# Deferring the last FFN activation spills from the up-projection into the down-projection loop

A Trainium2 kernel in Tile, reviewed for correctness before it was run.

## The reference

~~~python
import jax
import jax.numpy as jnp
from jax import lax
import numpy as np
D_MODEL = 1024
BATCH = 1
SEQ = 1024
DEPTH = 1
SSM_WIDTH = D_MODEL // 2
SSM_GROUP = 16
SSM_GROUPS = SSM_WIDTH // SSM_GROUP
SSM_STATE = 64
DT_MIN = 1e-3
DT_MAX = 1e-1
CONV_CH = D_MODEL // 2
CONV_K = 3
HEAD_DIM = 64
N_HEADS = (D_MODEL // 2) // HEAD_DIM
N_KV_HEADS = 2
GQA = N_HEADS // N_KV_HEADS
ATTN_WIDTH = N_HEADS * HEAD_DIM
KV_WIDTH = N_KV_HEADS * HEAD_DIM
CMP_BLOCK = 32
SEL_BLOCK = 64
N_SELECT = 16
WINDOW = 512
CMP_HIDDEN = 256
Q_CHUNK = 64
FORCE_SCORE = 1e4
NSA_BRANCHES = 3
MIX_BRANCHES = 3
D_FF = -(-8 * D_MODEL // (3 * 256)) * 256
RMS_EPS = 1e-6
IN_WIDTH = SSM_WIDTH + 3 * CONV_CH + ATTN_WIDTH + 6 * KV_WIDTH + N_HEADS * NSA_BRANCHES + MIX_BRANCHES * D_MODEL
kernel_name = 'hybrid_s5_conv_nsa_gated_trunk'
def rms_norm(x, g):
    xf = x.astype(jnp.float32)
    y = xf * lax.rsqrt(jnp.mean(xf * xf, axis=-1, keepdims=True) + RMS_EPS)
    return (y * g.astype(jnp.float32)).astype(x.dtype)
def masked_softmax(s, mask):
    s = jnp.where(mask, s, -jnp.inf)
    m = jnp.max(s, axis=-1, keepdims=True)
    m = jnp.where(jnp.isfinite(m), m, 0.0)
    e = jnp.exp(s - m)
    return e / jnp.maximum(jnp.sum(e, axis=-1, keepdims=True), 1e-30)
def split_projection(z):
    sizes = ([SSM_WIDTH, CONV_CH, CONV_CH, CONV_CH, ATTN_WIDTH] + [KV_WIDTH] * 6
             + [N_HEADS * NSA_BRANCHES, MIX_BRANCHES * D_MODEL])
    return jnp.split(z, np.cumsum(sizes)[:-1].tolist(), axis=-1)
def s5_mixer(u, lam_re, lam_im, b_re, b_im, c_re, c_im, d_skip, log_dt, w_glu):
    bsz, seq, _ = u.shape
    f32 = jnp.float32
    uf = u.astype(f32).reshape(bsz, seq, SSM_GROUPS, SSM_GROUP)
    lam = lax.complex(lam_re.astype(f32), lam_im.astype(f32))
    dt = jnp.exp(log_dt.astype(f32))[:, None]
    lam_bar = jnp.exp(lam * dt)
    b = lax.complex(b_re.astype(f32), b_im.astype(f32))
    b_bar = ((lam_bar - 1.0) / lam)[..., None] * b
    c = lax.complex(c_re.astype(f32), c_im.astype(f32))
    bu = jnp.einsum('bsgh,gph->bsgp', uf.astype(jnp.complex64), b_bar)
    a = jnp.broadcast_to(lam_bar, bu.shape)
    def combine(left, right):
        a_l, b_l = left
        a_r, b_r = right
        return a_r * a_l, a_r * b_l + b_r
    _, states = lax.associative_scan(combine, (a, bu), axis=1)
    y = jnp.einsum('bsgp,ghp->bsgh', states, c).real + d_skip.astype(f32).reshape(SSM_GROUPS, SSM_GROUP) * uf
    y = jax.nn.gelu(y.reshape(bsz, seq, SSM_WIDTH)).astype(u.dtype)
    y_lin, y_gate = jnp.split(y @ w_glu, 2, axis=-1)
    return y_lin * jax.nn.sigmoid(y_gate)
def short_conv_mixer(xin, gate_b, gate_c, conv_w, w_out):
    z = gate_c * xin
    z = lax.conv_general_dilated(z, conv_w[:, None, :], window_strides=(1,), padding=[(CONV_K - 1, 0)],
                                 dimension_numbers=('NWC', 'WIO', 'NWC'), feature_group_count=CONV_CH)
    return (gate_b * z) @ w_out
def nsa_mixer(q, k_cmp, v_cmp, k_sel, v_sel, k_win, v_win, gate_logits,
              q_norm_g, k_norm_g, cmp_pe, cmp_w1, cmp_w2, w_o):
    bsz, seq, _ = q.shape
    f32 = jnp.float32
    scale = HEAD_DIM ** -0.5
    pos = jnp.arange(seq)
    def heads(t, n):
        return t.reshape(bsz, seq, n, HEAD_DIM)
    q = rms_norm(heads(q, N_HEADS), q_norm_g).reshape(bsz, seq, N_KV_HEADS, GQA, HEAD_DIM)
    n_cmp = seq // CMP_BLOCK
    def compress(t, which):
        blocks = heads(t, N_KV_HEADS).reshape(bsz, n_cmp, CMP_BLOCK, N_KV_HEADS, HEAD_DIM) + cmp_pe[which][:, None, :]
        blocks = blocks.transpose(0, 1, 3, 2, 4).reshape(bsz, n_cmp, N_KV_HEADS, CMP_BLOCK * HEAD_DIM)
        return jax.nn.gelu(blocks @ cmp_w1[which]) @ cmp_w2[which]
    kc = rms_norm(compress(k_cmp, 0), k_norm_g[0])
    vc = compress(v_cmp, 1)
    s = jnp.einsum('bqhgd,bchd->bhgqc', q, kc).astype(f32) * scale
    cmp_end = (jnp.arange(n_cmp) + 1) * CMP_BLOCK - 1
    p_cmp = masked_softmax(s, cmp_end[None, :] <= pos[:, None])
    o_cmp = jnp.einsum('bhgqc,bchd->bqhgd', p_cmp.astype(vc.dtype), vc)
    n_blocks = seq // SEL_BLOCK
    n_top = min(N_SELECT, n_blocks)
    imp = jnp.sum(p_cmp, axis=2).reshape(bsz, N_KV_HEADS, seq, n_blocks, SEL_BLOCK // CMP_BLOCK).sum(-1)
    blk = jnp.arange(n_blocks)[None, :]
    cur = (pos // SEL_BLOCK)[:, None]
    forced = (blk == 0) | (blk == cur) | (blk == cur - 1)
    visible = blk * SEL_BLOCK <= pos[:, None]
    imp = jnp.where(forced, FORCE_SCORE, jnp.where(visible, imp, -jnp.inf))
    _, sel_idx = lax.top_k(imp, n_top)
    ks_blocks = rms_norm(heads(k_sel, N_KV_HEADS), k_norm_g[1]).reshape(
        bsz, n_blocks, SEL_BLOCK, N_KV_HEADS, HEAD_DIM).transpose(0, 3, 1, 2, 4)
    vs_blocks = heads(v_sel, N_KV_HEADS).reshape(
        bsz, n_blocks, SEL_BLOCK, N_KV_HEADS, HEAD_DIM).transpose(0, 3, 1, 2, 4)
    pad = ((0, 0), (WINDOW, 0), (0, 0), (0, 0))
    kw_pad = jnp.pad(rms_norm(heads(k_win, N_KV_HEADS), k_norm_g[2]), pad)
    vw_pad = jnp.pad(heads(v_win, N_KV_HEADS), pad)
    b_ix = jnp.arange(bsz)[:, None, None, None]
    h_ix = jnp.arange(N_KV_HEADS)[None, :, None, None]
    n_sel_keys = n_top * SEL_BLOCK
    def query_chunk(c):
        start = c * Q_CHUNK
        t = start + jnp.arange(Q_CHUNK)
        qc = lax.dynamic_slice_in_dim(q, start, Q_CHUNK, axis=1)
        idx = lax.dynamic_slice_in_dim(sel_idx, start, Q_CHUNK, axis=2)
        kg = ks_blocks[b_ix, h_ix, idx].reshape(bsz, N_KV_HEADS, Q_CHUNK, n_sel_keys, HEAD_DIM)
        vg = vs_blocks[b_ix, h_ix, idx].reshape(bsz, N_KV_HEADS, Q_CHUNK, n_sel_keys, HEAD_DIM)
        key_pos = (idx[..., None] * SEL_BLOCK + jnp.arange(SEL_BLOCK)).reshape(bsz, N_KV_HEADS, Q_CHUNK, n_sel_keys)
        s_sel = jnp.einsum('bqhgd,bhqkd->bhgqk', qc, kg).astype(f32) * scale
        p_sel = masked_softmax(s_sel, (key_pos <= t[:, None])[:, :, None])
        o_sel = jnp.einsum('bhgqk,bhqkd->bqhgd', p_sel.astype(vg.dtype), vg)
        kwc = lax.dynamic_slice_in_dim(kw_pad, start, Q_CHUNK + WINDOW, axis=1)
        vwc = lax.dynamic_slice_in_dim(vw_pad, start, Q_CHUNK + WINDOW, axis=1)
        wpos = (start - WINDOW + jnp.arange(Q_CHUNK + WINDOW))[None, :]
        wmask = (wpos <= t[:, None]) & (wpos > t[:, None] - WINDOW) & (wpos >= 0)
        s_win = jnp.einsum('bqhgd,bkhd->bhgqk', qc, kwc).astype(f32) * scale
        p_win = masked_softmax(s_win, wmask)
        o_win = jnp.einsum('bhgqk,bkhd->bqhgd', p_win.astype(vwc.dtype), vwc)
        return o_sel, o_win
    o_sel, o_win = lax.map(query_chunk, jnp.arange(seq // Q_CHUNK))
    def unchunk(o):
        return jnp.moveaxis(o, 0, 1).reshape(bsz, seq, N_KV_HEADS, GQA, HEAD_DIM)
    g = jax.nn.sigmoid(gate_logits.astype(f32)).reshape(bsz, seq, N_KV_HEADS, GQA, NSA_BRANCHES).astype(q.dtype)
    o = g[..., 0:1] * o_cmp + g[..., 1:2] * unchunk(o_sel) + g[..., 2:3] * unchunk(o_win)
    return o.reshape(bsz, seq, ATTN_WIDTH) @ w_o
def setup_inputs(seed: int = 0) -> dict:
    key = jax.random.key(seed)
    ks = jax.random.split(key, 24)
    f32 = jnp.float32
    nl, G, P, H = DEPTH, SSM_GROUPS, SSM_STATE, SSM_GROUP
    def nrm(k, shape, scale):
        return scale * jax.random.normal(k, shape, f32)
    return {
        'x': nrm(ks[0], (BATCH, SEQ, D_MODEL), 1.0),
        'mix_norm_g': 1.0 + nrm(ks[1], (nl, D_MODEL), 0.02),
        'w_in': nrm(ks[2], (nl, D_MODEL, IN_WIDTH), D_MODEL ** -0.5),
        'ssm_lam_re': -0.5 + nrm(ks[3], (nl, G, P), 0.01),
        'ssm_lam_im': jnp.pi * jnp.arange(P, dtype=f32) + nrm(ks[4], (nl, G, P), 0.01),
        'ssm_b_re': nrm(ks[5], (nl, G, P, H), (2 * H) ** -0.5),
        'ssm_b_im': nrm(ks[6], (nl, G, P, H), (2 * H) ** -0.5),
        'ssm_c_re': nrm(ks[7], (nl, G, H, P), 0.5 ** 0.5),
        'ssm_c_im': nrm(ks[8], (nl, G, H, P), 0.5 ** 0.5),
        'ssm_d': nrm(ks[9], (nl, SSM_WIDTH), 1.0),
        'ssm_log_dt': jax.random.uniform(ks[10], (nl, G), f32, float(np.log(DT_MIN)), float(np.log(DT_MAX))),
        'ssm_w_glu': nrm(ks[11], (nl, SSM_WIDTH, 2 * D_MODEL), SSM_WIDTH ** -0.5),
        'conv_w': nrm(ks[12], (nl, CONV_K, CONV_CH), CONV_K ** -0.5),
        'conv_w_out': nrm(ks[13], (nl, CONV_CH, D_MODEL), CONV_CH ** -0.5),
        'q_norm_g': 1.0 + nrm(ks[14], (nl, HEAD_DIM), 0.02),
        'k_norm_g': 1.0 + nrm(ks[15], (nl, NSA_BRANCHES, HEAD_DIM), 0.02),
        'cmp_pe': nrm(ks[16], (nl, 2, CMP_BLOCK, HEAD_DIM), 0.1),
        'cmp_w1': nrm(ks[17], (nl, 2, CMP_BLOCK * HEAD_DIM, CMP_HIDDEN), (CMP_BLOCK * HEAD_DIM) ** -0.5),
        'cmp_w2': nrm(ks[18], (nl, 2, CMP_HIDDEN, HEAD_DIM), CMP_HIDDEN ** -0.5),
        'nsa_w_o': nrm(ks[19], (nl, ATTN_WIDTH, D_MODEL), ATTN_WIDTH ** -0.5),
        'w_out': nrm(ks[20], (nl, D_MODEL, D_MODEL), D_MODEL ** -0.5),
        'ffn_norm_g': 1.0 + nrm(ks[21], (nl, D_MODEL), 0.02),
        'ffn_w_gate_up': nrm(ks[22], (nl, D_MODEL, 2 * D_FF), D_MODEL ** -0.5),
        'ffn_w_down': nrm(ks[23], (nl, D_FF, D_MODEL), D_FF ** -0.5),
    }
def reference(x, mix_norm_g, w_in, ssm_lam_re, ssm_lam_im, ssm_b_re, ssm_b_im, ssm_c_re, ssm_c_im,
              ssm_d, ssm_log_dt, ssm_w_glu, conv_w, conv_w_out, q_norm_g, k_norm_g, cmp_pe, cmp_w1,
              cmp_w2, nsa_w_o, w_out, ffn_norm_g, ffn_w_gate_up, ffn_w_down):
    bsz, seq, _ = x.shape
    for i in range(DEPTH):
        h = rms_norm(x, mix_norm_g[i])
        (u, c_b, c_c, c_x, q, k_c, v_c, k_s, v_s, k_w, v_w, nsa_gates, mix_gates) = split_projection(h @ w_in[i])
        y_ssm = s5_mixer(u, ssm_lam_re[i], ssm_lam_im[i], ssm_b_re[i], ssm_b_im[i], ssm_c_re[i], ssm_c_im[i],
                         ssm_d[i], ssm_log_dt[i], ssm_w_glu[i])
        y_conv = short_conv_mixer(c_x, c_b, c_c, conv_w[i], conv_w_out[i])
        y_attn = nsa_mixer(q, k_c, v_c, k_s, v_s, k_w, v_w, nsa_gates, q_norm_g[i], k_norm_g[i],
                           cmp_pe[i], cmp_w1[i], cmp_w2[i], nsa_w_o[i])
        gates = jax.nn.sigmoid(mix_gates.astype(jnp.float32)).astype(x.dtype).reshape(bsz, seq, MIX_BRANCHES, D_MODEL)
        mixed = gates[:, :, 0] * y_ssm + gates[:, :, 1] * y_conv + gates[:, :, 2] * y_attn
        x = x + mixed @ w_out[i]
        h = rms_norm(x, ffn_norm_g[i])
        f_gate, f_up = jnp.split(h @ ffn_w_gate_up[i], 2, axis=-1)
        x = x + (jax.nn.silu(f_gate) * f_up) @ ffn_w_down[i]
    return x
_drawn_inputs = setup_inputs
def setup_inputs(seed=0):
    import zlib
    import numpy as np
    out = dict(_drawn_inputs(seed))
    spreads = {}
    factors = {'mix_norm_g': 2.788,
     'ssm_lam_re': 200.0,
     'q_norm_g': 23.174,
     'k_norm_g': 23.972,
     'cmp_pe': 10.303,
     'ffn_norm_g': 11.93,
     'ssm_lam_im': 37.272,
     'ssm_b_re': 50.728,
     'ssm_b_im': 50.808,
     'ssm_c_re': 50.056,
     'ssm_c_im': 50.088,
     'ssm_log_dt': 38.408}
    for name, (base, spread) in spreads.items():
        noise = np.random.default_rng([zlib.crc32(name.encode()), seed]).standard_normal(out[name].shape)
        drawn = base * np.exp(spread * noise) if base else spread * noise
        out[name] = jnp.asarray(drawn.astype(out[name].dtype))
    for name, factor in factors.items():
        out[name] = (out[name] * factor).astype(out[name].dtype)
    return out
~~~

## The kernel before

This version passed the check below.

Parts that the change does not touch are left out, as marked.

~~~python
from contextlib import ExitStack
import concourse.bass as bass
import concourse.tile as tile
from concourse import mybir
from concourse._compat import with_exitstack
from concourse.masks import make_identity
F32 = mybir.dt.float32
F32R = mybir.dt.float32r
I32 = mybir.dt.int32
AF = mybir.ActivationFunctionType
OP = mybir.AluOpType
AX = mybir.AxisListType
P = 128
S = 1024
D = 1024
NT = S // P
KD = D // P
HALF = 512
EPS = 1e-6
BIG = 1e30
C_U, C_B, C_C, C_X, C_Q = 0, 512, 1024, 1536, 2048
C_KC, C_VC, C_KS, C_VS, C_KW, C_VW, C_NG, C_MG = 2560, 2688, 2816, 2944, 3072, 3200, 3328, 3352
D_FF = 2816
NF = D_FF // P
R_CW, R_LR, R_PE, R_LI, R_QG, R_KG, R_DT = 16, 28, 44, 76, 92, 93, 96
N_ROWS = 112
class Trunk:
    def __init__(self, ctx, tc, ins, out):
        self.ctx, self.tc, self.nc = ctx, tc, tc.nc
        self.i, self.out = ins, out
        self.pool = ctx.enter_context(tc.tile_pool(name="pages", bufs=1))
        self.psum = ctx.enter_context(tc.tile_pool(name="psum", bufs=1, space=bass.MemoryType.PSUM))
        self.dram = ctx.enter_context(tc.tile_pool(name="spill", bufs=1, space=bass.MemoryType.DRAM))
    N_PAGES = 44
    N_HALF = 14
    def page(self, name, dt=F32):
        return self.pool.tile([P, 1024], dt, tag="pg", name=name, bufs=self.N_PAGES)
    def half(self, name, dt=F32):
        return self.pool.tile([P, 512], dt, tag="hp", name=name, bufs=self.N_HALF)
    def const(self, name, shape, dt=F32):
        return self.pool.tile(shape, dt, tag=name, name=name, bufs=1)
    def acc(self, name="acc"):
        return self.psum.tile([P, 512], F32, tag="bank", name=name, bufs=4)
    def wide(self, name="wide"):
        return self.psum.tile([P, 1024], F32, tag="wide", name=name, bufs=2)
# ... lines 46 to 56 left out
    AHEAD = 2
    LOOK = 1
# ... lines 59 to 173 left out
    def norm_row(self, x, ss, act=0):
# ... lines 175 to 178 left out
        if act:
            nc.scalar.activation(xn, x, AF.Copy, scale=ss)
        else:
            nc.vector.tensor_scalar(xn, x, ss, None, op0=OP.mult)
        return xn
# ... lines 184 to 198 left out
    def kv_rows(self):
# ... lines 200 to 205 left out
        W = [self.weights() for _ in range(5)]
        A, B = (W[0], W[2]), (W[1], W[3], W[4])
# ... lines 208 to 262 left out
    def q_rows(self):
        nc = self.nc
        W = [self.weights() for _ in range(4)]
        self.q, self.ssq = [], self.const("ssq", [P, NT, 8])
        for t in range(NT):
# ... lines 268 to 276 left out
            nc.vector.tensor_reduce(self.ssq[:, t], sq.rearrange("p (n d) -> p n d", d=64), axis=AX.X, op=OP.add)
            self.q.append(q)
            for _ in range(2):
                next(self.side, None)
# ... lines 281 to 288 left out
    def cmp_rows(self, half):
# ... lines 290 to 294 left out
        for which in range(2):
            A = self.cA[which]
# ... lines 297 to 309 left out
            if half == 0:
                next(self.side, None)
            else:
                hi, lo = self.page("cAh", F32R), self.page("cAl", F32R)
                self.split(hi, lo, A)
                self.cA[which] = hi, lo
    def compress(self):
# ... lines 317 to 331 left out
        for which in range(2):
# ... lines 333 to 341 left out
            nc.scalar.activation(o[:64, :256], ps[:64, :256], AF.Gelu_apprx_tanh)
            h1.append(o)
        for which in range(2):
            ps = self.acc()
# ... lines 346 to 445 left out
    def scores(self, t, kv, pair, br):
        nc = self.nc
        nb = t + 1 if br == 0 else min(t + 1, 5)
        k0 = (t + 1 - nb) * P
        n = nb * P
        kh, kl = self.KS[br][kv]
        pieces = 1 if n <= 512 else 2
        w = n // pieces
        st = self.small()
        ph = []
        for hh in range(2):
# ... lines 457 to 462 left out
            v = ps.rearrange("p (c w) -> p c w", c=2)[:, :pieces, :w]
            m = self.mask[1] if n == 640 and br else self.mask[0][:, 1024 - n:]
            p = self.page("p")
            nc.vector.tensor_tensor_reduce(p[:, :n].rearrange("p (c w) -> p c w", c=pieces), v,
                                           m.rearrange("p (c w) -> p c w", c=pieces), scale=-1.0, scalar=BIG,
                                           op0=OP.add, op1=OP.min, accum_out=st[:, hh:hh + 1])
            nc.scalar.activation(p[:, :n], p[:, :n], AF.Exp, scale=-1.0, bias=st[:, hh:hh + 1],
                                 accum_out=st[:, 2 + hh:3 + hh])
            ph.append(p)
            if hh == 0:
                yield True
# ... lines 474 to 478 left out
        for hh in range(2):
            self.unscaled.append(((t, kv, pair, br), ph[hh][:, :n], r[:, hh:hh + 1]))
        self.scored[t, kv, pair, br] = ph, nb, k0 // P
        yield True
# ... lines 483 to 488 left out
    def small(self):
        return self.pool.tile([P, 8], F32, tag="small", name="small", bufs=6)
    def chunk(self, unit, c):
# ... lines 492 to 503 left out
        self.flush()
        self.late = (unit, c, m, hi, lo)
    late = None
    def flush(self):
        if self.late is None:
            return
        nc = self.nc
        ((t, kv, pair, br), ph, nb, b0), c, m, hi, lo = self.late
        self.late = None
        last = (pair, br) == (1, 1) and c + m == nb
        o = self.o[:, pair * 256:pair * 256 + 256]
# ... lines 515 to 540 left out
    def attention(self):
        self.spill_o = [self.dram.tile([P, 1024], F32, tag=f"so{a}", name=f"so{a}") for a in range(4)]
# ... lines 543 to 548 left out
        DEEP = 2
# ... lines 550 to 588 left out
    FR = (1.2, 0.8, 0.6, 0.52, 0.46, 0.44, 0.43, 0.42)
    def gates(self):
        nc = self.nc
        self.spill_g = [[self.dram.tile([P, 1024], F32, tag=f"sg{b}_{d}", name=f"sg{b}_{d}") for d in range(KD)]
# ... lines 593 to 601 left out
    def u_block(self, q, beside=None):
# ... lines 603 to 609 left out
        spill = self.dram.tile([P, 8, P], F32, tag=f"su{q}", name=f"su{q}")
        nc.sync.dma_start(spill, ut)
        self.U[q] = U = self.page("UT").rearrange("p (g n) -> p g n", g=8)
        nc.sync.dma_start(U, spill.rearrange("(g h) j n -> (h j) g n", g=8))
    def u_blocks(self):
        self.tab, self.U = {}, {}
# ... lines 616 to 625 left out
    def conv_rows(self):
        nc = self.nc
        self.cv, self.gp, self.gn_at, last = [], {}, 0, None
        for c in range(4):
# ... lines 630 to 648 left out
            for evac in (evac_c, evac_x, evac_b):
                yield from self.block(self.weights(), (self.hh, self.hl), range(KD), evac)
                if evac is evac_c and last is not None:
                    self.cv.append(self.halves(last))
            last = cv
        self.cv.append(self.halves(last))
    def cmul(self, eng, o, a, b, t, conj=False):
        (orr, oi), (ar, ai), (br, bi) = o, a, b
# ... lines 657 to 669 left out
    def s5_setup(self):
        nc, i = self.nc, self.i
        v = nc.vector
        N = 16
# ... lines 674 to 730 left out
        LP = self.LP
# ... lines 732 to 759 left out
        for n in range(10):
# ... lines 761 to 764 left out
            if n < 9:
                z2 = (wr, wi) if n % 2 == 0 else (cs, sn)
                self.cmul(v, z2, z, z, (t0, t1))
                self.unit(v, z2, (t0, t1))
# ... lines 769 to 817 left out
    def s5_tables(self, q, out):
        nc = self.nc
        v = nc.vector
        A = slice(4 * q, 4 * q + 4)
# ... lines 822 to 866 left out
    def s5_kernel(self, q, cr, bb):
        nc = self.nc
        M = self.page("M").rearrange("p (a g c) -> p a g c", a=4, g=2)
# ... lines 870 to 887 left out
    def s5_inputs(self, q, bp):
        nc = self.nc
        B = self.page("Bm").rearrange("p (a g c s) -> p a g c s", a=4, g=2, c=2)
# ... lines 891 to 899 left out
    def s5_scan(self, q, U, B, ep):
        nc = self.nc
        v = nc.vector
        V = self.page("V5").rearrange("p (c a n) -> p c a n", c=2, a=4)
# ... lines 904 to 908 left out
        for g in range(2):
            for c in range(2):
                o = V[g * 64:(g + 1) * 64, c]
                if c:
                    nc.scalar.activation(o, pv[c * 64:(c + 1) * 64, g], AF.Copy)
                else:
                    nc.vector.tensor_copy(o, pv[c * 64:(c + 1) * 64, g])
        self.fill(2 * self.F5)
# ... lines 917 to 935 left out
        X = self.page("X5").rearrange("p (a g n) -> p a g n", a=4, g=2)
# ... lines 937 to 949 left out
    def s5_out(self, q, U, M, X, cp):
        nc = self.nc
        Y = self.page("YN")
# ... lines 953 to 965 left out
        self.spill_y = spill = self.dram.tile([P, 8, P], F32, tag=f"sy{q}", name=f"sy{q}")
        nc.sync.dma_start(spill, Y.rearrange("p (g n) -> p g n", g=8))
    def s5_back(self):
        nc, spill = self.nc, self.spill_y
        yT = self.page("yT").rearrange("p (t n) -> p t n", t=8)
        back = spill.rearrange("(t h) g n -> t g h n", t=8)
        for t in range(8):
            nc.sync.dma_start(yT[:, t], back[7 - t])
        self.last = yT
    def s5_parts(self):
        hi, lo = self.page("mhi", F32R), self.page("mlo", F32R)
        cut = lambda x: x.rearrange("p (n t) -> p n t", t=8)
        self.split(cut(hi), cut(lo), self.last.rearrange("p t n -> p n t"))
        self.yT.append((hi, lo))
    F5, F5S = 8, 16
    F5B, due = 3.5, 0.0
# ... lines 982 to 985 left out
    def s5(self):
        self.yT = []
        tab = self.tab
        for q in range(4):
            bp, cr, bb, ep = tab.pop(q)
            M = self.s5_kernel(q, cr, bb)
            cp = self.s5_carry(cr)
            U = self.U[q]
            B = self.s5_inputs(q, bp)
            if q:
                self.s5_back()
            self.F5B = 3.5 if q < 3 else 5
            X = self.s5_scan(q, U, B, ep)
            if q < 3:
                self.F5B = 3.5 if q < 2 else 4.5
                for _ in self.s5_tables(q + 1, tab):
                    self.beat()
            else:
                self.s5_parts()
            self.fill(self.F5S)
# ... lines 1006 to 1025 left out
    def mix_plain(self, branch, src, first, beside=None):
# ... lines 1027 to 1030 left out
        for d in range(KD):
# ... lines 1032 to 1034 left out
            if first:
                self.m.append(self.page("m"))
            wd = lambda x: (lambda k: x[:, k * 256 + (d % 2) * P:k * 256 + (d % 2) * P + P])
            for half in range(2):
                s = slice(half * HALF, half * HALF + HALF)
                ps = self.acc()
                yield from self.prod(ps, (wd(w[0]), wd(w[1])),
                                     (lambda k: m[0][k][:, s], lambda k: m[1][k][:, s]), range(4))
                o = self.m[d] if first else g
                nc.vector.scalar_tensor_tensor(o[:, s], g[:, s], 1.0, ps, op0=OP.add, op1=OP.mult)
            if beside:
# ... lines 1046 to 1048 left out
    def mix_ssm(self):
# ... lines 1050 to 1052 left out
        for d in range(KD):
# ... lines 1054 to 1060 left out
            for z in (1, 0):
                wd = lambda x: (lambda k: x[:, z * 512 + k * P:z * 512 + k * P + P])
                for half in range(2):
# ... lines 1064 to 1067 left out
                    if z:
                        nc.scalar.activation(tg[:, s], ps, AF.Tanh, scale=0.5)
                    else:
                        nc.vector.scalar_tensor_tensor(tg[:, s], tg[:, s], 1.0, ps, op0=OP.add, op1=OP.mult)
            nc.vector.scalar_tensor_tensor(tg, g, 1.0, tg, op0=OP.add, op1=OP.mult)
            nc.vector.scalar_tensor_tensor(tg, tg, 0.5, self.m[d], op0=OP.mult, op1=OP.add)
            self.left_sums(d, tg)
    OUT = (1, 2, 5, 6, 3, 7, 4)
    def left_sums(self, d, tg):
# ... lines 1077 to 1079 left out
        if d % 2 == 0:
            self.left.append({"tg": tg, 1: p})
            return
        r = self.left[i]
# ... lines 1084 to 1094 left out
    def out_fetch(self, i):
# ... lines 1096 to 1098 left out
        for z in range(2):
            t = self.page("wo")
            self.nc.sync.dma_start(t, w[(2 * i + z) * P:(2 * i + z + 1) * P, :])
            r += [t[:, :512], t[:, 512:]]
        self.right.append(r)
    def out_start(self):
        self.out_seq = [(p, i) for p in self.OUT for i in range(4)]
# ... lines 1106 to 1119 left out
            v.tensor_tensor(b21, b21, b11, op=OP.subtract)
            v.tensor_tensor(b12, b22, b12, op=OP.subtract)
        self.out_parts[n] = w
    def out_rows(self):
        nc = self.nc
        v = nc.vector
        x2, ss, xn = {}, self.const("ss2", [P, NT]), {}
        self.spill_x = self.dram.tile([S, D], F32, tag="sx", name="sx")
        up = self.ffn_up()
        seq, parts = self.out_seq, {}
        def load(t):
            x2[t] = self.page("x2")
            nc.sync.dma_start(x2[t], self.i["x"][0, t * P:(t + 1) * P, :])
        def split(n):
            if n >= len(seq) or n in parts:
                return
            p, i = seq[n]
            if n not in self.out_parts:
                self.out_right(n)
            r = self.left[i]
            if p in (1, 2):
                t = r.pop(p)
            else:
                t = self.page("lp", F32R)
                self.split(t[:, :512], t[:, 512:], r["src"].pop(p))
            parts[n] = t, self.out_parts.pop(n)
        def mm(ps, n, t):
            p, i = seq[n]
            act, w = parts[n]
            for j, (x, y) in enumerate(((0, 0), (0, 1), (1, 0))):
                nc.tensor.matmul(ps, act[:, x * 512 + t * P:x * 512 + (t + 1) * P], w[:, y * 512:y * 512 + 512],
                                 start=i == 0 and j == 0 and p in (1, 5, 2), stop=i == 3 and j == 2,
                                 skip_group_check=True)
        def into(t, c, ps):
            o = x2[t][:, c * 512:c * 512 + 512]
            v.scalar_tensor_tensor(o, ps, 0.5, o, op0=OP.mult, op1=OP.add)
        def row(t, act, dve=False):
            if dve:
                v.tensor_tensor_reduce(self.page("junk"), x2[t], x2[t], scale=1.0, scalar=0.0, op0=OP.mult, op1=OP.add,
                                       accum_out=ss[:, t:t + 1])
            else:
                self.square_sum(x2[t], ss[:, t:t + 1])
            xn[t] = self.norm_row(x2[t], ss[:, t:t + 1], act)
            nc.sync.dma_start(self.spill_x[t * P:(t + 1) * P, :], x2[t])
            del x2[t]
        INTO = {1: ((0, 0),), 2: ((0, 0),), 5: ((1, 1),), 6: ((0, 1),), 3: ((0, 1),), 7: ((1, 1),), 4: ((1, 0),)}
        for t in range(4):
            load(t)
        first = [self.acc() for _ in range(4)]
        second = None
        for n, (p, i) in enumerate(seq[:-4]):
            if i == 0 and p in (5, 2):
                second = []
                for _ in range(2):
                    a = self.wide()
                    second += [a[:, :512], a[:, 512:]]
            if p == 2:
                load(4 + i)
            for m in range(n, n + 3):
                split(m)
            for t in range(4):
                ps = (first if p in (1, 6, 7) else second)[t]
                mm(ps, n, t)
                if i == 3:
                    for h, c in INTO[p]:
                        into(4 * h + t, c, ps)
            del parts[n]
            if p == 7 and i < 2:
                row(2 * i, 0)
                row(2 * i + 1, 0)
            if p == 7 and i == 0:
                next(up)
        n0 = len(seq) - 4
        for n in range(n0, n0 + 4):
            split(n)
        self.B, half0 = {}, [xn.pop(j) for j in range(4)]
        q = self.quadrants(half0, 0)
        for t in range(4):
            for n in range(n0, n0 + 4):
                mm(first[t], n, t)
            into(4 + t, 0, first[t])
            if t == 0:
                q += self.quadrants(half0, 4)
            elif t == 1:
                self.operand_b("11", q[:4])
                next(up)
            elif t == 2:
                self.operand_b("21", q[4:])
            if t:
                row(3 + t, t % 2, True)
        row(7, 0, True)
        parts.clear()
        next(up)
        half1 = [xn.pop(4 + j) for j in range(4)]
        b11, b21 = q[:4], q[4:]
        t1 = self.quadrants(half1, 0, b11)
        self.operand_b("T1", t1)
        next(up)
        b22 = self.quadrants(half1, 4)
        t2 = self.difference(v, b22, t1)
        self.operand_b("T2", t2)
        next(up)
        t3 = self.difference(v, t2, b11)
        self.operand_b("T3", t3)
        next(up)
        t4 = self.difference(v, b21, t2)
        self.operand_b("T4", t4)
        next(up)
        self.operand_b("22", b22)
        self.run(up)
    def quadrants(self, xs, k0, less=None):
        nc = self.nc
        r = []
        for k in range(k0, k0 + 4):
            if k % 2 == 0:
                page, two = self.page("bq"), self.wide()
            b = two[:, (k % 2) * 512:(k % 2) * 512 + 512]
            for j in range(4):
                nc.tensor.transpose(b[:, j * P:(j + 1) * P], xs[j][:, k * P:(k + 1) * P], self.ident)
            o = page[:, (k % 2) * 512:(k % 2) * 512 + 512]
            g = self.gn[:, 8 + k:9 + k]
            if less:
                nc.vector.scalar_tensor_tensor(o, b, g, less[k - k0], op0=OP.mult, op1=OP.subtract)
            else:
                nc.scalar.activation(o, b, AF.Identity, scale=g)
            r.append(o)
        return r
    def difference(self, eng, a, b):
        r = []
        for k in range(4):
            if k % 2 == 0:
                page = self.page("df")
            o = page[:, (k % 2) * 512:(k % 2) * 512 + 512]
            eng.tensor_tensor(o, a[k], b[k], op=OP.subtract)
            r.append(o)
        return r
    def operand_b(self, name, src):
        r = []
        for x in src:
            p = self.page("B", F32R)
            self.split(p[:, :512], p[:, 512:], x)
            r.append(p)
        self.B[name] = r
    ORDER = (1, 5, 2, 6, 7, 4, 3)
    RIGHT = {1: "11", 2: "21", 3: "22", 4: "T4", 5: "T1", 6: "T2", 7: "T3"}
    def ffn_up(self):
        nc = self.nc
        v = nc.vector
        gu = self.i["ffn_w_gate_up"][0]
        self.spill_a = {p: self.dram.tile([D_FF // 2, HALF], F32, tag=f"sa{p}", name=f"sa{p}") for p in self.ORDER}
        N = 3
        flat = [(i, z, p) for i in range(N) for p in (1, 2) for z in range(2)]
        flat += [(i, z, p) for i in range(N) for p in self.ORDER[1:] if p != 2 for z in range(2)]
        flat += [(i, z, p) for i in range(N, NF // 2) for z in range(2) for p in self.ORDER]
        groups = [(i, z, 0) for i in range(N) for z in range(2)]
        groups += [(i, z, 1) for i in range(1, NF // 2) for z in range(2)]
        raw, sums, ops, st = {}, {}, {}, {}
        def fetch(n):
            if n < len(groups):
                i, z, _ = groups[n]
                r = []
                for a in range(2):
                    t = self.page("raw")
                    c0 = z * D_FF + 2 * i * P
                    nc.sync.dma_start(t.rearrange("p (k c) -> p k c", k=4),
                                      gu[4 * a * P:4 * (a + 1) * P, c0:c0 + 256].rearrange("(k p) c -> p k c", p=P))
                    r.append(t.rearrange("p (k f c) -> p k f c", k=4, f=2))
                raw[groups[n]] = r
        def operand(n):
            if n >= len(flat) or flat[n] in ops:
                return
            i, z, p = flat[n]
            g = i, z, int(i >= N or i > 0 and p not in (1, 2))
            if g[2] == 0 and p == 2 and i < N - 2:
                fetch(groups.index(g) + 4)
            elif p == 5:
                fetch(max(groups.index(g) + 2, 2 * N + z))
            lo, hi = raw[g]
            a11, a21, a12, a22 = lo[:, :, 0], lo[:, :, 1], hi[:, :, 0], hi[:, :, 1]
            cut = lambda x: x.rearrange("p (k c) -> p k c", k=4)
            if p in (1, 2, 4):
                src = {1: a11, 2: a12, 4: a22}[p]
            else:
                src = cut(self.half("S"))
                x, y, op = {5: (a21, a22, OP.add), 6: (sums.get((i, z, 5)), a11, OP.subtract),
                            7: (a11, a21, OP.subtract), 3: (a12, sums.get((i, z, 6)), OP.subtract)}[p]
                v.tensor_tensor(src, x, y, op=op)
                if p in (5, 6):
                    sums[i, z, p] = src
            t = self.page("A", F32R)
            self.split(cut(t[:, :512]), cut(t[:, 512:]), src)
            ops[flat[n]] = t
        def finish(i, z, c, src, half, row):
            if z == 0:
                nc.scalar.activation(c, src, AF.Silu)
                st["sg", i, half, row] = c
                return
            s = st["sg", i, half, row]
            v.tensor_tensor(s, src, s, op=OP.mult)
            p = {(0, 0): 1, (0, 1): 2, (1, 1): 4}.get((half, row))
            if p:
                nc.sync.dma_start(self.spill_a[p][i * P:(i + 1) * P], s)
        def left(i):
            a11, a12, a21, a22 = (st.pop(("sg", i, half, row)) for half in range(2) for row in range(2))
            e = nc.gpsimd
            for p, o, x, y, op in ((5, a22, a21, a22, OP.add), (7, a21, a11, a21, OP.subtract),
                                   (6, a11, a22, a11, OP.subtract), (3, a12, a12, a11, OP.subtract)):
                e.tensor_tensor(o, x, y, op=op)
                nc.sync.dma_start(self.spill_a[p][i * P:(i + 1) * P], o)
            for row in range(2):
                st.pop(("sgp", i, row))
        def place(i, z, half, row):
            if z:
                return self.half("c")
            k = ("sgp", i, row)
            if k not in st:
                st[k] = self.page("sg")
            return st[k][:, half * HALF:half * HALF + HALF]
        for n in range(4):
            fetch(n)
        yield
        for n in range(5):
            operand(n)
        yield
        for n, (i, z, p) in enumerate(flat):
            if n in (5, 7, 9, 12, 14):
                yield
            if n == len(flat) - 5:
                self.down = self.ffn_down()
                next(self.down)
            for m in range(n, n + 4):
                operand(m)
            g = st.setdefault((i, z), {})
            if p == 1:
                g["X"], g["p1"] = self.acc(), self.half("p1")
            elif p == 5:
                w = self.wide()
                g["W"], g["Z"] = w[:, :512], w[:, 512:]
            elif p == 6:
                g["Y"] = self.acc()
            ps = g[{1: "X", 2: "X", 5: "W", 3: "W", 7: "Z", 4: "Z", 6: "Y"}[p]]
            A = ops[flat[n]]
            ops[flat[n]] = True
            B = self.B[self.RIGHT[p]]
            for k in range(4):
                s = slice(k * P, (k + 1) * P)
                s2 = slice(512 + k * P, 512 + (k + 1) * P)
                b = B[k]
                for j, (x, y) in enumerate(((A[:, s], b[:, :512]), (A[:, s], b[:, 512:]), (A[:, s2], b[:, :512]))):
                    nc.tensor.matmul(ps, x, y, start=p in (1, 5, 6, 7) and k + j == 0, stop=k == 3 and j == 2,
                                     skip_group_check=True)
            if p == 1:
                nc.scalar.activation(g["p1"], ps, AF.Copy)
            elif p == 2:
                finish(i, z, None if z else place(i, z, 0, 0), ps, 0, 0)
            elif p == 6:
                g["U2"] = self.half("U2")
                v.tensor_tensor(g["U2"], g["p1"], ps, op=OP.add)
            elif p == 7:
                u3 = self.half("U3")
                v.tensor_tensor(u3, g["U2"], ps, op=OP.add)
                c = place(i, z, 1, 1)
                v.tensor_tensor(c, u3, g["W"], op=OP.add)
                finish(i, z, c, c, 1, 1)
            elif p == 4:
                c = place(i, z, 0, 1)
                v.tensor_tensor(c, g["U2"], ps, op=OP.add)
                finish(i, z, c, c, 0, 1)
            elif p == 3:
                c = place(i, z, 1, 0)
                v.tensor_tensor(c, g["U2"], ps, op=OP.add)
                finish(i, z, c, c, 1, 0)
                st.pop((i, z))
                if z:
                    left(i)
    DOWN = (1, 5, 6, 3, 7, 2, 4)
    INTO = {1: (0, 0), 5: (1, 1), 6: (0, 1), 3: (0, 1), 7: (1, 1), 2: (0, 0), 4: (1, 0)}
    def ffn_down(self):
        nc = self.nc
        dn = self.i["ffn_w_down"][0]
        NI = NF // 2
        seq = [(p, i) for p in self.DOWN for i in range(NI)]
        raw, parts, page = {}, {}, {}
        def load(i, r, cs):
            if (i, r) not in page:
                page[i, r] = self.page("wd")
            nc.sync.dma_start(page[i, r][:, cs], dn[(2 * i + r) * P:(2 * i + r + 1) * P, cs])
        def fetch(n):
            if n < len(seq) and n not in raw:
                p, i = seq[n]
                if p == 1:
                    load(i, 0, slice(0, 2 * HALF))
                elif p in (5, 2):
                    load(i, 1, slice(HALF, 2 * HALF) if p == 5 else slice(0, HALF))
                raw[n] = self.half("araw")
                nc.sync.dma_start(raw[n], self.spill_a[p][i * P:(i + 1) * P])
        def right(p, i):
            x, y = page[i, 0], page.get((i, 1))
            return {1: x[:, :HALF], 5: x[:, :HALF], 6: x[:, :HALF], 7: x[:, HALF:],
                    3: y and y[:, HALF:], 2: y and y[:, :HALF], 4: y and y[:, :HALF]}[p]
        def follow(p, i):
            if p in (1, 5, 6, 2):
                x, y = page[i, 0], page.get((i, 1))
                b11, b12 = x[:, :HALF], x[:, HALF:]
                o, a, b = {1: lambda: (b11, b12, b11), 5: lambda: (b11, y[:, HALF:], b11),
                           6: lambda: (b12, y[:, HALF:], b12), 2: lambda: (y[:, :HALF], y[:, :HALF], b11)}[p]()
                nc.vector.tensor_tensor(o, a, b, op=OP.subtract)
        def split(n):
            if n < len(seq) and n not in parts:
                fetch(n)
                t, w = self.page("act", F32R), self.page("wdp", F32R)
                self.split(t[:, :512], t[:, 512:], raw[n])
                self.split(w[:, :512], w[:, 512:], right(*seq[n]))
                raw[n] = None
                parts[n] = t, w
                follow(*seq[n])
                for m in range(n + 1, n + 6):
                    fetch(m)
        split(0)
        yield
        first = [self.acc() for _ in range(4)]
        second = None
        x2, held = {}, {}
        for n, (p, i) in enumerate(seq):
            chain = p in (1, 6, 7, 4)
            if i == 0 and p in (5, 2):
                second = []
                for _ in range(2):
                    a = self.wide()
                    second += [a[:, :512], a[:, 512:]]
            if p in (6, 3) and i >= NI - 5 and i < NI - 1:
                h, t = int(p == 3), i - NI + 5
                x2[h, t] = x = self.page("x2")
                nc.sync.dma_start(x, self.spill_x[(h * 4 + t) * P:(h * 4 + t + 1) * P, :])
            if p in (7, 2) and i >= NI - 5 and i < NI - 1:
                h, c = self.INTO[p]
                t = i - NI + 5
                o = x2[h, t][:, c * 512:c * 512 + 512]
                nc.vector.tensor_tensor(o, o, held[p, t], op=OP.add)
            for m in range(n, n + 3):
                split(m)
            act, w = parts.pop(n)
            for t in range(4):
                ps = (first if chain else second)[t]
                for j, (x, y) in enumerate(((0, 0), (0, 1), (1, 0))):
                    nc.tensor.matmul(ps, act[:, x * 512 + t * P:x * 512 + (t + 1) * P], w[:, y * 512:y * 512 + 512],
                                     start=i == 0 and j == 0 and p in (1, 5, 2), stop=i == NI - 1 and j == 2,
                                     skip_group_check=True)
                if i < NI - 1:
                    continue
                h, c = self.INTO[p]
                if p in (1, 5):
                    if t % 2 == 0:
                        two = self.page("held")
                    held[{1: 2, 5: 7}[p], t] = o = two[:, t % 2 * 512:t % 2 * 512 + 512]
                    nc.scalar.activation(o, ps, AF.Copy)
                    continue
                cs = slice(c * 512, c * 512 + 512)
                o = x2[h, t][:, cs]
                nc.vector.tensor_tensor(o, o, ps, op=OP.add)
                if p in (3, 7, 2, 4):
                    nc.sync.dma_start(self.out[0, (h * 4 + t) * P:(h * 4 + t + 1) * P, cs], o)
    def weight_list(self):
        i = self.i
        w = i["w_in"][0]
        ks = [self.cols(w, 4 * a, 4, C_KS, 256) for a in range(2)]
        kw = [self.cols(w, 3 * b, min(3, KD - 3 * b), C_KW, 280) for b in range(3)]
        L = [ks[0], kw[0], ks[1], kw[1], kw[2]]
        L += [self.cols(w, 0, KD, C_KC, P), self.cols(w, 0, KD, C_VC, P)]
        L += [self.cols(w, 2 * a, 2, C_Q, 512) for a in range(4)]
        w1 = [self.cols(i["cmp_w1"][0, n // 4], 4 * (n % 4), 4, 0, 256, "w1") for n in range(8)]
        g = [self.cols(w, 0, KD, C_MG + n * P, P, "g") for n in range(24)]
        L += g[:2] + w1[:3] + g[2:3] + w1[3:7] + g[3:4] + w1[7:] + g[4:]
        u = [self.cols(w, 0, KD, C_U + q * P, P) for q in range(4)]
        L += u[:3]
        for c in range(4):
            L += [self.cols(w, 0, KD, c0 + c * P, P) for c0 in (C_C, C_X, C_B)]
        L += u[3:]
        for m in (i["conv_w_out"][0], i["nsa_w_o"][0]):
            L += [self.cols(m, 0, 4, d * 256, 256) for d in range(4)]
        gl = i["ssm_w_glu"][0]
        def glu(d):
            def f(t):
                v = t.rearrange("p (z k c) -> p z k c", z=2, k=4)
                return [(v[:, z], gl[:, z * D + d * P:z * D + d * P + P].rearrange("(k p) c -> p k c", p=P))
                        for z in range(2)]
            f.used, f.key = 1024, None
            return f
        L += [glu(d) for d in range(KD)]
        return L
@with_exitstack
def trunk_kernel(ctx, tc, ins, out):
    k = Trunk(ctx, tc, ins, out)
    nc = k.nc
    xs = [k.load_x(0)]
    k.constants()
    k.AHEAD, k.LOOK = 0, 0
    k.stream(k.weight_list())
    params = k.parameters()
    for n in range(2):
        k._fetch(n)
    xs.append(k.load_x(1))
    for n in range(2, 5):
        k._fetch(n)
    for t in range(2, 5):
        xs.append(k.load_x(t))
    next(params)
    for t in range(5, NT):
        xs.append(k.load_x(t))
    for n in range(5, 7):
        k._fetch(n)
    ss = k.const("ssx", [P, NT])
    k.hh = [k.page("hh", F32R) for _ in range(KD)]
    k.hl = [k.page("hl", F32R) for _ in range(KD)]
    def norm(t):
        k.square_sum(xs[t], ss[:, t:t + 1])
        return k.norm_row(xs[t], ss[:, t:t + 1])
    xn = norm(0)
    for n in range(2):
        k._split(n)
    k.h_block(0, xn)
    for n in range(2, 5):
        k._split(n)
    xn = norm(1)
    k.side = k.s5_setup()
    for t in k.kv_rows():
        if t + 1 < NT:
            k.h_block(t + 1, xn)
        if t + 2 < NT:
            xn = norm(t + 2)
        if t == 4:
            k.run(params)
        if t == 6:
            for n in range(5, 7):
                k._split(n)
            for n in range(7, 11):
                k._fetch(n)
    k.AHEAD, k.LOOK = 2, 1
    k.masks()
    k.run(k.cmp_rows(0))
    for n in range(7, 11):
        k._split(n)
    k.run(k.cmp_rows(1))
    k.run(k.q_rows())
    k.filler = k.gates()
    k.k_stacks(0)
    k.k_stacks(1)
    k.run(k.side)
    k.QS = {}
    k.gate_values()
    k.q_stack(0)
    for n in k.compress():
        k.fill(n or 1)
    k.attention()
    k.drain()
    k.run(k.u_blocks())
    def tail():
        yield from k.conv_rows()
        k.gate_fetch(0)
        yield from k.u_block(3)
        raw, o = [], []
        def split(d):
            if 1 <= d < 5:
                raw.append(k.page("oraw"))
                nc.sync.dma_start(raw[-1], k.spill_o[d - 1])
            if d >= 4:
                o.append(k.halves(raw[d - 4]))
        yield from k.mix_plain(1, k.cv, True, split)
        yield from k.mix_plain(2, o, False)
    k.LOOK = 2
    k.filler = tail()
    with tc.manual_schedule(engines={mybir.EngineType.PE}):
        k.fill(24)
        k.s5()
        k.drain()
    k.run(k.mix_ssm())
    k.out_rows()
    k.run(k.down)
_INS = ['x', 'mix_norm_g', 'w_in', 'ssm_lam_re', 'ssm_lam_im', 'ssm_b_re', 'ssm_b_im', 'ssm_c_re', 'ssm_c_im',
        'ssm_d', 'ssm_log_dt', 'ssm_w_glu', 'conv_w', 'conv_w_out', 'q_norm_g', 'k_norm_g', 'cmp_pe', 'cmp_w1',
        'cmp_w2', 'nsa_w_o', 'w_out', 'ffn_norm_g', 'ffn_w_gate_up', 'ffn_w_down']
def kernel(**inputs):
    import numpy as np
    import concourse.bacc as bacc
    from concourse.bass_utils import run_bass_kernel_spmd
    nc = bacc.Bacc("TRN2", target_bir_lowering=False, num_devices=1, dynamic_dma_scratch_size=4096)
    arrays, args = {}, {}
    for name in _INS:
        a = np.ascontiguousarray(inputs[name])
        arrays[f"in_{name}_dram"] = a
        args[name] = nc.dram_tensor(f"in_{name}_dram", a.shape, mybir.dt.from_np(a.dtype), kind="ExternalInput").ap()
    out = nc.dram_tensor("out_0_dram", (1, S, D), F32, kind="ExternalOutput").ap()
# ... lines 1612 to 1616 left out
~~~

## The change

The up-projection writes seven DRAM operands per row block, `spill_a[p]`, which the down-projection later loads as left-hand sides. For the final row block those stores are issued at the phase change, where they share the sync queue with the down-projection's first weight and activation loads. The change collects the last block's stores in `self.late` and issues them a few trips into `ffn_down`. The early loads then go first, and the stores land before their blocks are wanted.

~~~diff
--- before.py
+++ after.py
@@ -1266,9 +1266,9 @@
         nc = self.nc
         v = nc.vector
         gu = self.i["ffn_w_gate_up"][0]
         self.spill_a = {p: self.dram.tile([D_FF // 2, HALF], F32, tag=f"sa{p}", name=f"sa{p}") for p in self.ORDER}
-        N = 3
+        N, self.late = 3, []
         flat = [(i, z, p) for i in range(N) for p in (1, 2) for z in range(2)]
         flat += [(i, z, p) for i in range(N) for p in self.ORDER[1:] if p != 2 for z in range(2)]
         flat += [(i, z, p) for i in range(N, NF // 2) for z in range(2) for p in self.ORDER]
         groups = [(i, z, 0) for i in range(N) for z in range(2)]
@@ -1317,16 +1317,22 @@
             s = st["sg", i, half, row]
             v.tensor_tensor(s, src, s, op=OP.mult)
             p = {(0, 0): 1, (0, 1): 2, (1, 1): 4}.get((half, row))
             if p:
-                nc.sync.dma_start(self.spill_a[p][i * P:(i + 1) * P], s)
+                spill(p, i, s)
+        def spill(p, i, s):
+            d = self.spill_a[p][i * P:(i + 1) * P]
+            if i == NF // 2 - 1:
+                self.late.append((d, s))
+            else:
+                nc.sync.dma_start(d, s)
         def left(i):
             a11, a12, a21, a22 = (st.pop(("sg", i, half, row)) for half in range(2) for row in range(2))
             e = nc.gpsimd
             for p, o, x, y, op in ((5, a22, a21, a22, OP.add), (7, a21, a11, a21, OP.subtract),
                                    (6, a11, a22, a11, OP.subtract), (3, a12, a12, a11, OP.subtract)):
                 e.tensor_tensor(o, x, y, op=op)
-                nc.sync.dma_start(self.spill_a[p][i * P:(i + 1) * P], o)
+                spill(p, i, o)
             for row in range(2):
                 st.pop(("sgp", i, row))
         def place(i, z, half, row):
             if z:
@@ -1455,8 +1461,11 @@
                 h, c = self.INTO[p]
                 t = i - NI + 5
                 o = x2[h, t][:, c * 512:c * 512 + 512]
                 nc.vector.tensor_tensor(o, o, held[p, t], op=OP.add)
+            if n == 4:
+                for d, o in self.late:
+                    nc.sync.dma_start(d, o)
             for m in range(n, n + 3):
                 split(m)
             act, w = parts.pop(n)
             for t in range(4):
~~~

## The check

The check is the build for the chip, then a run in the instruction-level simulator with its race detector on. The run must end, and the outputs must be finite and agree with the reference within bounds. The ways it can end:

A. it passes
B. a data race: two accesses to the same memory (SBUF, PSUM or DRAM) that nothing orders, a PSUM bank conflict among them
C. a semaphore race: a wait that different increments can meet, or an increment or clear that is not ordered with a wait and can change what the wait sees
D. deadlock or hang: instructions wait on each other for ever, whether the build finds the cycle, the simulator stops, or the run times out
E. NaN or inf turns up in an output or on the way
F. wrong values: finite, but they differ from the reference by more than the check allows
G. a read of memory that was never written or still holds another tile's data, or an access out of bounds
H. the build refuses the kernel: no space, an operand or instruction that the hardware rules do not allow, or a check of the builder such as low-precision accumulation
I. the chip stops the program with an error

## The review, before the run

**Index limits.** `NF // 2` is 11, so the deferred block is i = 10, rows 1280 to 1407 of each `spill_a[p]`. Seven stores are deferred: p = 1, 2 and 4 from `finish`, and p = 5, 7, 6 and 3 from `left`. All are issued under `if n == 4:`, ahead of that trip's splits.

**Who reads block 10, and when (least trusted place).** `seq` starts with p = 1, so `seq[10]` is (1, 10). `fetch(10)` emits `nc.sync.dma_start(raw[n], self.spill_a[p][i * P:(i + 1) * P])`.
- `split(n)` ends with `for m in range(n + 1, n + 6): fetch(m)`, and trip n calls `split(n)` to `split(n + 2)`. Trip n therefore reaches `fetch(n + 7)`.
- The priming `split(0)` fetches 0 to 5. Trip 0 reaches 7, trip 1 reaches 8, trip 2 reaches 9, and trip 3 calls `split(5)`, which reaches 10.
- The load of (1, 10) is traced in trip 3. Its store is traced in trip 4, one trip too late.

Tile takes dependencies from traced order. It sees a read followed by a write, so it orders the store after the load. That is no race, but the load returns DRAM rows nothing has written. No older data lies in those rows of `sa1`, and the simulator supplies NaN. The load into `araw` reads that NaN, and `araw` feeds both halves of `split`, then the p = 1 matmuls into `first`. That chain feeds the output.

**What the deferred sources hold.** `self.late.append((d, s))` keeps a view, not a copy. The p = 1, 2 and 4 sources are a11, a12 and a22, slices of the `sg` pages.
- `left(10)` then overwrites them in place: a22 becomes a21 − a22, a11 becomes the p = 6 operand, and a12 becomes the p = 3 operand.
- Previously the stores were traced before `left`, so Tile made the overwrites wait.
- Now the late stores write p = 5 data into `spill_a[4]`, p = 6 data into `spill_a[1]` and p = 3 data into `spill_a[2]`. Moving the flush to trip 3 would still leave wrong finite values.
- The p = 5, 7, 6 and 3 stores are sound, because their slices are final when stored.

**Other readers of block 10.** For p = 5 the index is 21, and the remaining products come later still. All are loaded after trip 4, so only p = 1 reads too early.

**Slots.** The deferral keeps two `sg` pages alive until trip 4. By the end of trip 3 `ffn_down` has asked for 11 `wd` pages and 12 `act`/`wdp` pages. With the two `sg` pages that is 25 of 44, even if none is released. The `B` and `A` pages free as the up matmuls finish, and none of them waits on a late store. The `araw` halves number 11 of 14 through trip 3, and the up phase's halves drain independently. No cycle found.

**Name reuse.** `self.late` is also the attribute `flush` tests with `if self.late is None`. The visible call to `flush` is in `chunk`, which serves attention, and that finishes before `ffn_up` starts. It is harmless in the code shown.

**List completeness.** `ffn_up` is run to its end by `self.run(up)` before `k.run(k.down)`, so all seven entries exist at trip 4. The early `next(self.down)` stops after `split(0)`, which reads only blocks 0 to 5, all stored directly.

**PSUM, dtypes, semaphores.** Banks, start flags and shapes are unchanged. Every semaphore is Tile's.

The p = 1 read of unwritten DRAM comes first. It should show as NaN; the main doubt is whether the simulator names it an uninitialised read instead.

Chances: A 2%, B 3%, C 1%, D 3%, E 56%, F 12%, G 22%, H 1%, I 0%.

Forecast: E.

## The result

The version produced NaN or inf.

~~~text
NonfiniteError: sa1_10374 has 65536 nan elements, 100%
~~~

## The repair

A later version passed the same check. Against the failing version:

~~~diff
--- before.py
+++ after.py
@@ -1218,19 +1218,18 @@
         b22 = self.quadrants(half1, 4)
         t2 = self.difference(v, b22, t1)
         self.operand_b("T2", t2)
         next(up)
         t3 = self.difference(v, t2, b11)
         self.operand_b("T3", t3)
         next(up)
         t4 = self.difference(v, b21, t2)
         self.operand_b("T4", t4)
-        next(up)
         self.operand_b("22", b22)
         self.run(up)
     def quadrants(self, xs, k0, less=None):
         nc = self.nc
         r = []
         for k in range(k0, k0 + 4):
             if k % 2 == 0:
                 page, two = self.page("bq"), self.wide()
             b = two[:, (k % 2) * 512:(k % 2) * 512 + 512]
@@ -1312,49 +1311,47 @@
         def finish(i, z, c, src, half, row):
             if z == 0:
                 nc.scalar.activation(c, src, AF.Silu)
                 st["sg", i, half, row] = c
                 return
             s = st["sg", i, half, row]
             v.tensor_tensor(s, src, s, op=OP.mult)
             p = {(0, 0): 1, (0, 1): 2, (1, 1): 4}.get((half, row))
             if p:
-                spill(p, i, s)
-        def spill(p, i, s):
-            d = self.spill_a[p][i * P:(i + 1) * P]
-            if i == NF // 2 - 1:
-                self.late.append((d, s))
-            else:
-                nc.sync.dma_start(d, s)
+                nc.sync.dma_start(self.spill_a[p][i * P:(i + 1) * P], s)
         def left(i):
             a11, a12, a21, a22 = (st.pop(("sg", i, half, row)) for half in range(2) for row in range(2))
             e = nc.gpsimd
             for p, o, x, y, op in ((5, a22, a21, a22, OP.add), (7, a21, a11, a21, OP.subtract),
                                    (6, a11, a22, a11, OP.subtract), (3, a12, a12, a11, OP.subtract)):
                 e.tensor_tensor(o, x, y, op=op)
-                spill(p, i, o)
+                d = self.spill_a[p][i * P:(i + 1) * P]
+                if i == NF // 2 - 1:
+                    self.late.append((d, o))
+                else:
+                    nc.sync.dma_start(d, o)
             for row in range(2):
                 st.pop(("sgp", i, row))
         def place(i, z, half, row):
             if z:
                 return self.half("c")
             k = ("sgp", i, row)
             if k not in st:
                 st[k] = self.page("sg")
             return st[k][:, half * HALF:half * HALF + HALF]
         for n in range(4):
             fetch(n)
         yield
         for n in range(5):
             operand(n)
         yield
         for n, (i, z, p) in enumerate(flat):
-            if n in (5, 7, 9, 12, 14):
+            if n in (5, 7, 9, 12):
                 yield
             if n == len(flat) - 5:
                 self.down = self.ffn_down()
                 next(self.down)
             for m in range(n, n + 4):
                 operand(m)
             g = st.setdefault((i, z), {})
             if p == 1:
                 g["X"], g["p1"] = self.acc(), self.half("p1")
@@ -1456,19 +1453,19 @@
             if p in (6, 3) and i >= NI - 5 and i < NI - 1:
                 h, t = int(p == 3), i - NI + 5
                 x2[h, t] = x = self.page("x2")
                 nc.sync.dma_start(x, self.spill_x[(h * 4 + t) * P:(h * 4 + t + 1) * P, :])
             if p in (7, 2) and i >= NI - 5 and i < NI - 1:
                 h, c = self.INTO[p]
                 t = i - NI + 5
                 o = x2[h, t][:, c * 512:c * 512 + 512]
                 nc.vector.tensor_tensor(o, o, held[p, t], op=OP.add)
-            if n == 4:
+            if n == 8:
                 for d, o in self.late:
                     nc.sync.dma_start(d, o)
             for m in range(n, n + 3):
                 split(m)
             act, w = parts.pop(n)
             for t in range(4):
                 ps = (first if chain else second)[t]
                 for j, (x, y) in enumerate(((0, 0), (0, 1), (1, 0))):
                     nc.tensor.matmul(ps, act[:, x * 512 + t * P:x * 512 + (t + 1) * P], w[:, y * 512:y * 512 + 512],
~~~

## Which parts matter

Each of these was run through the same check:

- only the part of the repair at lines 1227 to 1227 (from `next(up)`) of the failing version: produced NaN or inf, as before
- only the part of the repair at lines 1334 to 1334 (from `spill(p, i, o)`) of the failing version: produced NaN or inf, as before
- only the part of the repair at lines 1465 to 1465 (from `if n == 4:`) of the failing version: produced NaN or inf, as before
- the repair without its part at lines 1321 to 1327 (from `spill(p, i, s)`) of the failing version: produced NaN or inf, as before
- the repair without its part at lines 1351 to 1351 (from `if n in (5, 7, 9, 12, 14):`) of the failing version: passed the check
- the repair without its part at lines 1465 to 1465 (from `if n == 4:`) of the failing version: passed the check

## Why

**The fault.** In the failing version `finish` hands its three stores per row block to `spill`. For the last block, i = 10, that helper only does `self.late.append((d, s))`. The stores are traced later, in `ffn_down`, under `if n == 4:`.

`seq` starts with eleven p = 1 entries, so `seq[10]` is (1, 10), which loads rows 1280 to 1407 of `spill_a[1]`. The prefetch reaches it as follows:

- `split(0)`, before the loop, fetches 0 to 5 through `for m in range(n + 1, n + 6):`.
- Trip 0 newly splits 1 and 2, and so fetches up to 7.
- Trip 1 splits 3 and fetches 8. Trip 2 splits 4 and fetches 9.
- Trip 3 splits 5 and fetches 10.

The load of block 10 is therefore traced in trip 3 and its store in trip 4. Tile orders accesses as traced, so the store waits for the load. `sa1` has a tag of its own, and nothing had written those rows. The simulator fills such memory with NaN. One block is 128 × 512 = 65536 elements, which matches "sa1_10374 has 65536 nan elements, 100%". The message does not print the rows or the instruction, so this match is an inference from the count and the tile name.

**What removes it.** In the repair `finish` again issues `nc.sync.dma_start(self.spill_a[p][i * P:(i + 1) * P], s)` at once. The p = 1 store is then traced in the up phase, ahead of every load of block 10. The run of the repair without this part still gave NaN. That is a cure, because the data is now written before it is read.

The new body of `left` still defers p = 5, 7, 6 and 3. It has to change with `finish` only because the helper `spill` is removed. On its own it gave NaN. Those four deferrals are harmless: the earliest reader is (5, 10), index 21, fetched in trip 14.

**What has nothing to do with it.**
- Moving the flush to `if n == 8:` gave NaN alone, and the repair without it passed.
- Dropping 14 from the yield list: the repair without it passed.
- Removing one `next(up)` gave NaN alone. No run leaves it out of the full repair. By reading, it goes with the dropped 14 (one yield fewer, one `next(up)` fewer); taken alone it only moves the interleaving of `ffn_up`, and `self.run(up)` still completes it.

The smallest repair by reading is to change only the `spill(p, i, s)` call in `finish` back to the direct store, leaving the helper for `left` (not run).

**A second fault underneath.** `self.late` holds views. `left(10)` overwrites a22 with the p = 5 operand, a11 with the p = 6 operand and a12 with the p = 3 operand. A store deferred past it would put those into `spill_a[4]`, `spill_a[1]` and `spill_a[2]`. The direct stores in `finish` come before `left`, so the same lines remove this too. No run isolates it: every variant that kept those stores deferred ended in NaN. That it would give wrong finite values is read from the code, not run.

## On a chip

By the code, yes: the load would return whatever those DRAM rows last held, and the p = 1 product for block 10 would be wrong, with nothing in the kernel shown to report it. The late p = 2 and p = 4 stores would also write the wrong operands for their later readers. This rests on the traced order in the code; nothing shown ran on a chip.

## The review in hindsight

The forecast was right. The deciding step was counting the prefetch instead of trusting the trip number: "trip 3 calls `split(5)`, which reaches 10", against stores flushed in trip 4. It then named the tile (`sa1`), the missing writer and the NaN, and the element count in the message agrees.

It also saw that the deferred p = 1, 2 and 4 sources are overwritten by `left`, and that the p = 5, 7, 6 and 3 stores are sound. The repair draws the same line, sending the first three directly and deferring only the other four. The runs do not separately confirm the overwrite. The 22% kept for G was a fair doubt about how the simulator would label the same event. One slip shows: the review says a22 becomes a21 − a22, but the p = 5 entry in `left` uses `OP.add`, so it becomes the sum. The conclusion does not depend on the sign, since a22 is overwritten either way.

## What to carry to other kernels

When a store is moved later, find the first load of the same rows through the prefetch chain, not through the trip that consumes them; here the load ran seven entries ahead of its trip. Tile keeps the traced order of accesses to the same rows, so a load traced before its store does not wait for that store.
Check each deferred item separately: four of the seven stores could wait, and the p = 1 store could not. A list of deferred stores holds views, so look also for in-place updates of the source between the append and the flush.
